# A change to a kernel

A Trainium2 kernel in Tile for eight cores. Each change is traced through the code before it is run; then its result is given, and at the end why.

## The inputs

From the reference program:

~~~python
D_MODEL = 1024
BATCH = 1
SEQ = 1024
DEPTH = 1
GRID_W = 64
N_HEADS = 8
HEAD_DIM = 64
ATTN_WIDTH = N_HEADS * HEAD_DIM
CONV_WIDTH = D_MODEL // 2
CONV_K = 3
WIN_ROWS_MAX = 8
WIN_COLS = 16
Q_COL_BLOCK = 16
KEY_COL_SPAN = 32
D_FF = 4 * D_MODEL
EPS = 1e-6
NEG_INF = -1e30
PROJ_SPLITS = [ATTN_WIDTH, ATTN_WIDTH, ATTN_WIDTH, CONV_WIDTH, CONV_WIDTH, CONV_WIDTH, D_MODEL]
PROJ_WIDTH = 3 * ATTN_WIDTH + 3 * CONV_WIDTH + 2 * D_MODEL
kernel_name = "hybrid_natten2d_shortconv_gated_encoder"
_drawn_inputs = setup_float32
def setup_float32(seed: int = 0) -> dict:
    key = jax.random.key(0)
    ks = jax.random.split(key, 16)
    f32 = jnp.float32
    def nrm(k, shape, scale):
        return jax.random.normal(k, shape, f32) * scale
    return {
        "x": nrm(ks[0], (BATCH, SEQ, D_MODEL), 1.0),
        "norm1_g": 1.0 + nrm(ks[1], (DEPTH, D_MODEL), 0.02),
        "w_in": nrm(ks[2], (DEPTH, D_MODEL, PROJ_WIDTH), D_MODEL ** -0.5),
        "q_norm_g": 1.0 + nrm(ks[3], (DEPTH, HEAD_DIM), 0.02),
        "k_norm_g": 1.0 + nrm(ks[4], (DEPTH, HEAD_DIM), 0.02),
        "rpb": nrm(ks[5], (DEPTH, N_HEADS, 2 * WIN_ROWS_MAX - 1, 2 * WIN_COLS - 1), 0.5),
        "conv_w": nrm(ks[6], (DEPTH, CONV_K, CONV_WIDTH), CONV_K ** -0.5),
        "w_attn_branch": nrm(ks[7], (DEPTH, ATTN_WIDTH, D_MODEL), ATTN_WIDTH ** -0.5),
        "w_conv_branch": nrm(ks[8], (DEPTH, CONV_WIDTH, D_MODEL), CONV_WIDTH ** -0.5),
        "w_o": nrm(ks[9], (DEPTH, D_MODEL, D_MODEL), D_MODEL ** -0.5),
        "norm2_g": 1.0 + nrm(ks[10], (DEPTH, D_MODEL), 0.02),
        "w_mlp_in": nrm(ks[11], (DEPTH, D_MODEL, D_FF), D_MODEL ** -0.5),
        "w_mlp_out": nrm(ks[12], (DEPTH, D_FF, D_MODEL), D_FF ** -0.5),
    }
def setup_float32(seed=0):
    import zlib
    import numpy as np
    out = dict(_drawn_inputs(seed))
    spreads = {}
    factors = {'norm1_g': 2.842, 'q_norm_g': 22.906, 'k_norm_g': 28.354, 'norm2_g': 12.19, 'rpb': 34.065}
    for name, (base, spread) in spreads.items():
        noise = np.random.default_rng([zlib.crc32(name.encode()), seed]).standard_normal(out[name].shape)
        drawn = base * np.exp(spread * noise) if base else spread * noise
        out[name] = __import__('jax').numpy.asarray(drawn.astype(out[name].dtype))
    for name, factor in factors.items():
        out[name] = (out[name] * factor).astype(out[name].dtype)
    return out
def setup_inputs():
    return {k: jnp.asarray(v).astype(jnp.bfloat16) for k, v in setup_float32(0).items()}
~~~

## The kernel

This version passes the check below.

~~~python
import contextlib
from concourse import bass, mybir
from concourse.libnrt import (
    PhysicalAddress,
    get_dma_mask_from_physical,
    logical_to_physical_core_id,
)
BF = mybir.dt.bfloat16
F32 = mybir.dt.float32
ALU = mybir.AluOpType
ACT = mybir.ActivationFunctionType
AX = mybir.AxisListType
PSUM = bass.MemoryType.PSUM
DRAM = bass.MemoryType.DRAM
GROUP = [list(range(8))]
ARMS = 256
EPS = 1e-6
NEG = -1e30
def input_shard_spec():
    eight = ("core_a", "core_b", "hbm")
    return {
        "x": (None, eight, None),
        "rpb": (None, eight, None, None),
        "conv_w": (None, None, eight),
        "w_mlp_in": (None, None, "hbm"),
        "w_mlp_out": (None, "hbm", None),
    }
def phys(arm, rank):
    lg = arm.logical - arm.logical % 8 + rank
    return logical_to_physical_core_id(lg, arm.node_id_4, trn_type="TRN2")
def bits(mask):
    return [e for e in range(16) if mask >> e & 1]
def kernel(tc, ins, outs):
    nc = tc.nc
    with contextlib.ExitStack() as es:
        build(tc, nc, ins, outs, es)
def build(tc, nc, ins, outs, es):
    x = ins["x"][0]
    w_in = ins["w_in"][0]
    out = outs[0][0]
    w_mi = ins["w_mlp_in"][0]
    w_mo = ins["w_mlp_out"][0]
    cst = es.enter_context(tc.tile_pool(name="cst", bufs=1))
    wts = es.enter_context(tc.tile_pool(name="wts", bufs=1))
    act = es.enter_context(tc.tile_pool(name="act", bufs=1))
    wrk = es.enter_context(tc.tile_pool(name="wrk", bufs=2))
    sml = es.enter_context(tc.tile_pool(name="sml", bufs=4))
    dram = es.enter_context(tc.tile_pool(name="scr", bufs=1, space=DRAM))
    ps = es.enter_context(tc.tile_pool(name="ps", bufs=8, space=PSUM))
    E = mybir.EngineType
    man = contextlib.ExitStack()
    man.enter_context(tc.manual_schedule(engines={E.PE, E.Activation, E.DVE, E.Pool, E.SP}))
    xall = act.tile([128, 4, 8, 256], BF, name="xall")
    msall3 = act.tile([128, 8, 2], F32, name="msall")
    msall = msall3[:, :, 0]
    rs = msall3[:, :, 1]
    oown = act.tile([128, 8, 64], BF, name="oown")
    yown = act.tile([128, 4, 128], BF, name="yown")
    npeer = act.tile([128, 8, 128], BF, name="npeer")
    prec = act.tile([128, 1024], BF, name="prec")
    chunks = ((0, 256), (256, 512), (512, 768), (768, 1024))
    gaths = []
    for i, (c0, c1) in enumerate(chunks):
        gath = act.tile([128, 8, c1 - c0], BF, name=f"gath{i}")
        gaths.append(gath)
    cc = es.enter_context(
        tc.collective(
            replica_groups=GROUP,
            shared_outs=[xall[:], msall3[:], oown[:], yown[:], npeer[:], prec[:]] + [g[:] for g in gaths],
            sems=15,
        )
    )
    xo = cst.tile([128, 1024], BF, name="xo")
    nc.sync.dma_start(xo[:, 0:512], x[:, 0:512])
    nc.sync.dma_start(xo[:, 512:1024], x[:, 512:1024])
    pr1 = cst.tile([8, 128], BF, name="pr1")
    prm = cst.tile([24, 128], BF, name="prm")
    prq = cst.tile([2, 128], BF, name="prq")
    rp = cst.tile([15, 128], BF, name="rp")
    warm = cst.tile([128, 512], BF, name="warm")
    nc.vector.memset(warm[:], 0.0)
    nc.vector.memset(rp[:], 0.0)
    nc.vector.memset(prq[:], 0.0)
    nc.vector.memset(prm[:], 0.0)
    warm1 = cst.tile([128, 1], BF, name="warm1")
    nc.vector.memset(warm1[:], 1.0)
    onesb = cst.tile([128, 128], BF, name="onesb")
    nc.vector.memset(onesb[:], 1.0)
    onesf = cst.tile([64, 128], F32, name="onesf")
    nc.vector.memset(onesf[:], 1.0)
    mhalf = cst.tile([128, 8], F32, name="mhalf")
    nc.vector.memset(mhalf[:], -0.5)
    tiny = cst.tile([128, 1], F32, name="tiny")
    nc.vector.memset(tiny[:], 0.0)
    pid_sp = nc.sync.partition_id()
    pid_act = nc.scalar.partition_id()
    wqkv = wts.tile([128, 8, 192], BF, name="wqkv")
    wcv = wts.tile([128, 8, 192], BF, name="wcv")
    src = w_in[:, 0:3072].rearrange("(k p) (s n) -> p k s n", p=128, s=6)
    for i in range(6):
        k, g = i // 3 * 4, i % 3
        eng = nc.scalar if i % 2 == 0 else nc.sync
        pid = pid_act if i % 2 == 0 else pid_sp
        eng.dma_start(wqkv[:, k : k + 4, g * 64 : g * 64 + 64], src[:, k : k + 4, g, bass.ds(pid * 64, 64)])
    dummy = cst.tile([128, 1], F32, name="dummy")
    nc.scalar.activation(dummy[:], tiny[:], ACT.Exp)
    idf = cst.tile([128, 128], F32, name="idf")
    nc.gpsimd.memset(idf[:], 0.0)
    nc.gpsimd.affine_select(out=idf[:], in_=idf[:], compare_op=ALU.not_equal, fill=1.0, base=0, pattern=[[-1, 128]], channel_multiplier=1)
    nc.gpsimd.dma_start(pr1[:], ins["norm1_g"][0].rearrange("(k p) -> k p", p=128))
    nc.gpsimd.dma_start(rp[:, 48:79], ins["rpb"][0, 0])
    idb = cst.tile([128, 128], BF, name="idb")
    nc.vector.tensor_copy(idb[:], idf[:])
    wscr = dram.tile([15, 128], BF, name="wscr")
    def keep_warm(n):
        pw = ps.tile([128, 512], F32, name="ps")
        for _ in range(n):
            nc.tensor.matmul(pw[:], warm[:, 0:128], warm[:], start=True, stop=True)
    keep_warm(4)
    xoT = act.tile([128, 8, 128], BF, name="xoT")
    for h in range(4):
        pu = ps.tile([128, 2, 128], BF, name="ps")
        for k in range(2):
            nc.tensor.transpose(pu[:, k, :], xo[:, (h * 2 + k) * 128 : (h * 2 + k + 1) * 128], idb[:])
        nc.vector.tensor_copy(xoT[:, 2 * h : 2 * h + 2, :], pu[:])
    keep_warm(2)
    pp0 = ps.tile([128, 8], BF, name="ps")
    nc.tensor.transpose(pp0[:], pr1[:], idb[0:8, 0:8])
    keep_warm(5)
    g1 = cst.tile([128, 8], F32, name="g1")
    nc.vector.tensor_copy(g1[:], pp0[:])
    junk2 = cst.tile([128, 512], BF, name="junk2")
    ssa = cst.tile([128, 1], F32, name="ssa")
    ssb = cst.tile([128, 1], F32, name="ssb")
    msb = cst.tile([128, 1], F32, name="msb")
    mro = cst.tile([128, 2], F32, name="mro")
    rso = mro[:, 1:2]
    def gather_part(h):
        inc = cc.remote_dma_broadcast_einops(
            xall[:, h], xoT[:, h * 2 : h * 2 + 2, :].rearrange("p k n -> p (k n)"), remote_sem=cc.sems[(8, 9, 13, 14)[h]], repeat="R p f -> S p R f"
        )
        cc.wait_inc(cc.sems[(8, 9, 13, 14)[h]], inc, acquire=[xall[:, h]])
    gather_part(0)
    nc.gpsimd.dma_start(prq[0:1, 0:64], ins["q_norm_g"][0:1])
    nc.gpsimd.dma_start(prq[1:2, 0:64], ins["k_norm_g"][0:1])
    gather_part(1)
    nc.gpsimd.dma_start(wscr[:], rp[:])
    msk = cst.tile([128, 64], F32, name="msk")
    mskb = cst.tile([128, 64], BF, name="mskb")
    nc.gpsimd.memset(msk[:], 0.0)
    for h in (0, 64):
        nc.gpsimd.affine_select(out=msk[h : h + 64, 0:48], in_=msk[h : h + 64, 0:48], compare_op=ALU.is_ge, fill=NEG, base=8, pattern=[[1, 48]], channel_multiplier=-1)
    nc.vector.tensor_tensor_reduce(junk2[:], xo[:, 0:512], xo[:, 0:512], 1.0, 0.0, ALU.mult, ALU.add, ssb[:])
    for k in range(2):
        nc.vector.tensor_scalar(wqkv[:, k, :], wqkv[:, k, :], g1[:, k : k + 1], None, ALU.mult)
    nc.vector.tensor_tensor_reduce(junk2[:], xo[:, 512:1024], xo[:, 512:1024], 1.0, ssb[:], ALU.mult, ALU.add, ssa[:])
    nc.vector.tensor_scalar(mro[:, 0:1], ssa[:], 1.0 / 1024, EPS, ALU.mult, ALU.add)
    gather_part(2)
    nc.gpsimd.tensor_tensor(rso, mro[:, 0:1], mhalf[:, 0:1], ALU.pow)
    diag = cst.tile([128, 128], BF, name="diag")
    for k in range(2, 6):
        nc.vector.tensor_scalar(wqkv[:, k, :], wqkv[:, k, :], g1[:, k : k + 1], None, ALU.mult)
    inc = cc.remote_dma_broadcast_einops(msall3[:], mro[:], remote_sem=cc.sems[10], repeat="R p f -> S p R f")
    cc.wait_inc(cc.sems[10], inc, acquire=[msall3[:]])
    tok0 = cst.tile([128, 1], F32, name="tok0")
    sent0 = nc.gpsimd.memset(tok0[:], 0.0).ins
    flip = cst.tile([64, 128], BF, name="flip")
    nc.gpsimd.memset(flip[:], 0.0)
    nc.gpsimd.affine_select(out=flip[:].rearrange("p (a b) -> p a b", a=2), in_=flip[:].rearrange("p (a b) -> p a b", a=2), compare_op=ALU.not_equal, fill=1.0, base=-63, pattern=[[0, 2], [1, 64]], channel_multiplier=1)
    for h in (0, 64):
        nc.gpsimd.affine_select(out=msk[h : h + 64, 16:64], in_=msk[h : h + 64, 16:64], compare_op=ALU.is_ge, fill=NEG, base=7 - 16, pattern=[[-1, 48]], channel_multiplier=1)
    gather_part(3)
    tok1 = cst.tile([128, 1], F32, name="tok1")
    sent = nc.gpsimd.memset(tok1[:], 0.0).ins
    toep = cst.tile([64, 15, 64], BF, name="toep")
    wap = wscr[:]
    nc.gpsimd.dma_start(toep[:], bass.AP(wap.tensor, wap.offset, [[1, 64], [128, 15], [1, 64]]))
    nc.gpsimd.dma_start(prm[18:21, 0:64], ins["conv_w"][0])
    nc.gpsimd.dma_start(prm[8:16, :], ins["norm2_g"][0].rearrange("(k p) -> k p", p=128))
    loads = []
    def wload(dst, srcap, after=None):
        ins_ = nc.sync.dma_start(dst, srcap).ins
        lag = 3 if 38 <= len(loads) <= 44 else 4
        dep = after if after is not None else (loads[-lag] if len(loads) >= lag else None)
        if dep is not None:
            tc.add_manual_dep(ins_, dep.name, mybir.DependencyInfo(mybir.DependencyClass.Sync, mybir.DependencyReason.DATA))
        loads.append(ins_)
    for k in range(8):
        wload(
            wcv[:, k, :].rearrange("p (s j) -> p s j", s=3),
            src[:, k, 3:6, bass.ds(pid_sp * 64, 64)],
            after=sent0 if k < 4 else sent,
        )
    wgt = wts.tile([128, 8, 2048], BF, name="wgt")
    gsrc = w_in[:, 3072:5120].rearrange("(k p) n -> p k n", p=128)
    wa = wts.tile([128, 4, 1024], BF, name="wa")
    wc = wts.tile([128, 4, 1024], BF, name="wc")
    wo = wts.tile([128, 8, 1024], BF, name="wo")
    wmi = wts.tile([128, 8, 2048], BF, name="wmi")
    for c in (2, 3, 0, 1):
        for h in range(2):
            f = c * 512 + h * 256
            for k in (0, 4):
                wload(wgt[:, k : k + 4, f : f + 256], gsrc[:, k : k + 4, f : f + 256])
    for dst, nm in ((wc, "w_conv_branch"), (wa, "w_attn_branch")):
        bsrc = ins[nm][0].rearrange("(k p) n -> p k n", p=128)
        for k in range(4):
            wload(dst[:, k, :], bsrc[:, k, :])
    osrc = ins["w_o"][0].rearrange("(k p) n -> p k n", p=128)
    for k in range(8):
        wload(wo[:, k, :], osrc[:, k, :])
    misrc = w_mi.rearrange("(k p) n -> p k n", p=128)
    for h in range(8):
        for k in (0, 4):
            wload(wmi[:, k : k + 4, h * 256 : h * 256 + 256], misrc[:, k : k + 4, h * 256 : h * 256 + 256])
    uT = act.tile([128, 8, 128], BF, name="uT")
    rb = cst.tile([128, 128], F32, name="rb")
    def row_scale():
        prb = ps.tile([128, 512], F32, name="ps")
        nc.tensor.matmul(prb[:, 0:128], onesb[:], diag[:], start=True, stop=True)
        nc.scalar.copy(rb[:], prb[:, 0:128])
    def own_norm(ks):
        for k in ks:
            nc.vector.scalar_tensor_tensor(uT[:, k, :], xoT[:, k, :], g1[:, k : k + 1], rb[:], ALU.mult, ALU.mult)
    pg = cst.tile([128, 24], F32, name="pg")
    g2 = pg[:, 8:16]
    cwf = pg[0:64, 18:21]
    gqk = cst.tile([64, 1], F32, name="gqk")
    grow = cst.tile([128, 64], F32, name="grow")
    dg = cst.tile([64, 64], F32, name="dg")
    def qk_gain():
        pq0 = ps.tile([128, 2], BF, name="ps")
        nc.tensor.transpose(pq0[:], prq[:], idb[0:2, 0:2])
        gg = cst.tile([128, 2], F32, name="gg")
        nc.vector.tensor_copy(gg[:], pq0[:])
        nc.vector.scalar_tensor_tensor(gqk[:], gg[0:64, 0:1], 8.0, gg[0:64, 1:2], ALU.mult, ALU.mult)
        nc.vector.tensor_scalar(dg[:], idf[0:64, 0:64], gqk[:], None, ALU.mult)
    def qk_gain_rows():
        pq1 = ps.tile([128, 512], F32, name="ps")
        nc.tensor.matmul(pq1[:, 0:64], onesf[:], dg[:], start=True, stop=True)
        nc.scalar.copy(grow[:], pq1[:, 0:64])
    def small_vectors():
        pq0 = ps.tile([128, 24], BF, name="ps")
        nc.tensor.transpose(pq0[:], prm[:], idb[0:24, 0:24])
        nc.vector.tensor_copy(pg[:], pq0[:])
    btab = cst.tile([128, 16, 64], BF, name="btab")
    bint = cst.tile([128, 9, 64], BF, name="bint")
    def bias_table():
        for d0, dn in ((0, 8), (8, 7)):
            pt = ps.tile([128, 8, 64], F32, name="ps")
            nc.tensor.matmul(pt[:, 0:dn, :], flip[:], toep[:, d0 : d0 + dn, :], start=True, stop=False)
            nc.tensor.matmul(pt[:, 0:dn, :], idb[:], mskb[:].unsqueeze(1).to_broadcast([128, dn, 64]), start=False, stop=True)
            for h in (0, 1):
                sl = slice(64 * h, 64 * h + 64)
                nc.scalar.copy(btab[sl, d0 + h : d0 + h + dn, :], pt[sl, 0:dn, :])
    def bias_inner():
        nc.gpsimd.tensor_copy(bint[0:64, 0:8, :], btab[0:64, 3:11, :])
        nc.gpsimd.tensor_copy(bint[64:128, 1:9, :], btab[64:128, 4:12, :])
    rs2 = cst.tile([128, 8], F32, name="rs2")
    em = cst.tile([128, 8], F32, name="em")
    vt = act.tile([128, 8, 64], BF, name="vt")
    qT = act.tile([64, 1024], BF, name="qT")
    kT = act.tile([64, 1024], BF, name="kT")
    zT = act.tile([64, 1026], BF, name="zT")
    cT = act.tile([64, 1024], BF, name="cT")
    hold = {}
    def xs(t, k):
        return xall[:, k // 2, t, (k % 2) * 128 : (k % 2 + 1) * 128]
    def qkv(t2, h):
        if h == 0:
            hold["j", t2] = ps.tile([128, 2, 256], F32, name="ps")
        pj = hold["j", t2]
        for i in range(2):
            for k in range(2 * h, 2 * h + 2):
                nc.tensor.matmul(pj[:, i, 0:192], xs(2 * t2 + i, k), wqkv[:, k, :], start=i == 0 and k == 0, stop=i == 1 and k == 7)
    def qkv_e(t2):
        pj = hold["j", t2]
        sq = wrk.tile([128, 2, 128], F32, name="sq", bufs=4)
        nc.scalar.activation(sq[:], pj[:, :, 0:128], ACT.Square)
        s2 = sml.tile([128, 4], F32, name="s2")
        nc.vector.tensor_reduce(s2[:], sq[:].rearrange("p i (a b) -> p (i a) b", a=2), axis=AX.X, op=ALU.add)
        m2 = sml.tile([128, 2, 2], F32, name="m2")
        nc.vector.tensor_tensor(
            m2[:],
            s2[:].rearrange("p (i a) -> p i a", a=2),
            em[:, 2 * t2 : 2 * t2 + 2].unsqueeze(2).to_broadcast([128, 2, 2]),
            ALU.add,
        )
        r2 = sml.tile([128, 4], F32, name="r2")
        nc.gpsimd.tensor_tensor(r2[:], m2[:].rearrange("p i a -> p (i a)"), mhalf[:, 0:4], ALU.pow)
        hold["r", t2] = r2
    def qkv_v(t2):
        pj = hold["j", t2]
        for i in range(2):
            t = 2 * t2 + i
            nc.scalar.mul(vt[:, t, :], pj[:, i, 128:192], rs[:, t : t + 1])
    def qkv_e2(t2):
        pj = hold["j", t2]
        r2 = hold["r", t2]
        qk = wrk.tile([128, 2, 128], BF, name="qk", bufs=4)
        nc.vector.tensor_tensor(
            qk[:, :, 0:64],
            pj[:, :, 0:64],
            r2[:].rearrange("p (i a) -> p i a", a=2)[:, :, 0:1].to_broadcast([128, 2, 64]),
            ALU.mult,
        )
        for i in range(2):
            nc.vector.scalar_tensor_tensor(qk[:, i, 64:128], pj[:, i, 64:128], r2[:, 2 * i + 1 : 2 * i + 2], grow[:], ALU.mult, ALU.mult)
        hold["k", t2] = qk
    def qkv_t(t2):
        qk = hold["k", t2]
        ts = slice(t2 * 256, t2 * 256 + 256)
        pq = ps.tile([128, 2, 128], BF, name="ps")
        for i in range(2):
            nc.tensor.transpose(pq[:, i, :], qk[:, i, :], idb[:])
        nc.vector.tensor_copy(qT[:, ts], pq[0:64].rearrange("p a b -> p (a b)"))
        nc.vector.tensor_copy(kT[:, ts], pq[64:128].rearrange("p a b -> p (a b)"))
    def cv(t):
        pj = ps.tile([128, 512], F32, name="ps")
        for k in range(8):
            nc.tensor.matmul(pj[:, 0:192], xs(t, k), wcv[:, k, :], start=k == 0, stop=k == 7)
        hold["p", t] = pj[:, 0:192]
    def cv_pair(t2, h):
        if h == 0:
            pj = ps.tile([128, 2, 256], F32, name="ps")
            for i in range(2):
                hold["p", 2 * t2 + i] = pj[:, i, 0:192]
        for i in range(2):
            for k in range(4 * h, 4 * h + 4):
                nc.tensor.matmul(hold["p", 2 * t2 + i], xs(2 * t2 + i, k), wcv[:, k, :], start=i == 0 and k == 0, stop=i == 1 and k == 7)
    def cv_e(t):
        pj = hold["p", t]
        cm = wrk.tile([128, 64], F32, name="cm", bufs=4)
        nc.scalar.mul(cm[:], pj[:, 64:128], rs2[:, t : t + 1])
        cz = wrk.tile([128, 128], BF, name="cz", bufs=4)
        nc.scalar.mul(cz[:, 0:64], pj[:, 0:64], rs[:, t : t + 1])
        hold["c", t] = cz, cm
    def cv_z(t):
        pj = hold["p", t]
        cz, cm = hold["c", t]
        nc.vector.tensor_tensor(cz[:, 64:128], pj[:, 128:192], cm[:], ALU.mult)
    def cv_t(t):
        cz, _ = hold["c", t]
        pz = ps.tile([128, 128], BF, name="ps")
        nc.tensor.transpose(pz[:], cz[:], idb[:])
        nc.scalar.copy(cT[:, t * 128 : (t + 1) * 128], pz[0:64, :])
        nc.scalar.copy(zT[:, 1 + t * 128 : 129 + t * 128], pz[64:128, :])
    osend = act.tile([128, 8, 64], BF, name="osend")
    att = {}
    def geom(p):
        r = 2 * p
        return r, 4 <= r <= 10, min(max(r - 4, 0), 8)
    def att_s(p):
        r, inner, s = geom(p)
        n = 576 if inner else 512
        q = qT[:, p * 128 : (p + 1) * 128]
        sb = wrk.tile([128, 576], F32, name="sb")
        pa = ps.tile([128, 512], F32, name="ps")
        nc.tensor.matmul(pa[:], q, kT[:, s * 64 : s * 64 + 512], start=True, stop=True)
        mx = sml.tile([128, 1], F32, name="mx")
        if inner:
            pb = ps.tile([128, 512], F32, name="ps")
            nc.tensor.matmul(pb[:, 0:64], q, kT[:, s * 64 + 512 : s * 64 + 576], start=True, stop=True)
            bias = bint[:].rearrange("p a b -> p (a b)")
            m0 = sml.tile([128, 1], F32, name="m0")
            nc.vector.tensor_tensor_reduce(sb[:, 0:512], pa[:], bias[:, 0:512], -1.0, 3.0e38, ALU.add, ALU.min, m0[:])
            nc.vector.tensor_tensor_reduce(sb[:, 512:576], pb[:, 0:64], bias[:, 512:576], -1.0, m0[:], ALU.add, ALU.min, mx[:])
        else:
            d0 = s - r + 7
            bias = btab[:, d0 : d0 + 8, :].rearrange("p a b -> p (a b)")
            nc.vector.tensor_tensor_reduce(sb[:, 0:512], pa[:], bias, -1.0, 3.0e38, ALU.add, ALU.min, mx[:])
        att[p] = sb, mx, n
    def att_e(p):
        sb, mx, n = att[p]
        pe = wrk.tile([128, 576], BF, name="pe")
        ls = sml.tile([128, 1], F32, name="ls")
        nc.scalar.activation(pe[:, 0:n], sb[:, 0:n], ACT.Exp, bias=mx[:], scale=-1.0, accum_out=ls[:])
        att[p] = (pe, ls)
    def att_t(p):
        r, inner, s = geom(p)
        pe, ls = att[p]
        pt = ps.tile([128, 5, 128], BF, name="ps")
        pT = wrk.tile([128, 5, 128], BF, name="pT")
        for b in range(4):
            nc.tensor.transpose(pt[:, b, :], pe[:, b * 128 : (b + 1) * 128], idb[:])
        if inner:
            nc.tensor.transpose(pt[0:64, 4, :], pe[:, 512:576], idb[:])
        nc.vector.tensor_copy(pT[:, 0:4, :], pt[:, 0:4, :])
        if inner:
            nc.vector.tensor_copy(pT[0:64, 4, :], pt[0:64, 4, :])
        rl = sml.tile([128, 1], F32, name="rl")
        nc.vector.reciprocal(rl[:], ls[:])
        att[p] = (pT, rl)
    def att_o(p):
        r, inner, s = geom(p)
        pT, rl = att[p]
        po = ps.tile([128, 512], F32, name="ps")
        for b in range(4):
            nc.tensor.matmul(po[:, 0:64], pT[:, b, :], vt[:, s // 2 + b, :], start=b == 0, stop=b == 3 and not inner)
        if inner:
            nc.tensor.matmul(po[:, 0:64], pT[0:64, 4, :], vt[0:64, s // 2 + 4, :], start=False, stop=True)
        nc.scalar.mul(osend[:, p, :], po[:, 0:64], rl[:])
    gt = act.tile([128, 16, 128], BF, name="gt")
    gps = {}
    def gate(i):
        g = (i + 8) % 16
        j = i % 2
        if j == 0:
            gps[0] = ps.tile([128, 2, 128], F32, name="ps")
        pg_ = gps[0]
        c = g * 128
        for k in range(8):
            nc.tensor.matmul(pg_[:, j, :], wgt[:, k, c : c + 128], uT[:, k, :], start=k == 0, stop=k == 7)
        if j == 1:
            nc.scalar.activation(gt[:, g - 1 : g + 1, :], pg_[:], ACT.Tanh, scale=0.5)
    ysend = act.tile([64, 8, 128], BF, name="ysend")
    yf = ysend[:].rearrange("p a b -> p (a b)")
    def conv_steps(o, e):
        n = e - o
        ca = wrk.tile([64, n], F32, name="da", bufs=1)
        cb = wrk.tile([64, n], F32, name="db", bufs=1)
        return [
            lambda: nc.vector.tensor_scalar(ca[:], zT[:, o:e], cwf[:, 0:1], None, ALU.mult),
            lambda: nc.vector.scalar_tensor_tensor(cb[:], zT[:, o + 1 : e + 1], cwf[:, 1:2], ca[:], ALU.mult, ALU.add),
            lambda: nc.vector.scalar_tensor_tensor(ca[:], zT[:, o + 2 : e + 2], cwf[:, 2:3], cb[:], ALU.mult, ALU.add),
            lambda: nc.vector.tensor_tensor(yf[:, o:e], ca[:], cT[:, o:e], ALU.mult),
        ]
    def conv_pool(o, e):
        n = e - o
        ca = wrk.tile([64, 512], F32, name="ca")
        cb = wrk.tile([64, 512], F32, name="cb", bufs=1)
        cd = wrk.tile([64, 512], F32, name="cd", bufs=1)
        nc.gpsimd.tensor_scalar(ca[:, 0:n], zT[:, o:e], cwf[:, 0:1], None, ALU.mult)
        nc.gpsimd.tensor_scalar(cb[:, 0:n], zT[:, o + 1 : e + 1], cwf[:, 1:2], None, ALU.mult)
        nc.gpsimd.tensor_scalar(cd[:, 0:n], zT[:, o + 2 : e + 2], cwf[:, 2:3], None, ALU.mult)
        nc.gpsimd.tensor_tensor(ca[:, 0:n], ca[:, 0:n], cb[:, 0:n], ALU.add)
        nc.gpsimd.tensor_tensor(cb[:, 0:n], ca[:, 0:n], cd[:, 0:n], ALU.add)
        nc.gpsimd.tensor_tensor(yf[:, o:e], cb[:, 0:n], cT[:, o:e], ALU.mult)
    def wcv_scale(ks, on_pool):
        for k in ks:
            if on_pool:
                nc.gpsimd.tensor_scalar(wcv[:, k, :], wcv[:, k, :], g1[:, k : k + 1], None, ALU.mult)
            else:
                nc.vector.tensor_scalar(wcv[:, k, :], wcv[:, k, :], g1[:, k : k + 1], None, ALU.mult)
    for t2 in range(4):
        qkv(t2, 0)
    nc.vector.tensor_scalar(diag[:], idb[:], rso, None, ALU.mult)
    row_scale()
    own_norm(range(4))
    for k in range(6, 8):
        nc.vector.tensor_scalar(wqkv[:, k, :], wqkv[:, k, :], g1[:, k : k + 1], None, ALU.mult)
    nc.vector.memset(bint[0:64, 8, :], NEG)
    nc.vector.memset(bint[64:128, 0, :], NEG)
    nc.vector.reciprocal(rs2[:], msall)
    nc.vector.tensor_scalar(em[:], msall, 64 * EPS, None, ALU.mult)
    nc.vector.memset(zT[:, 0:1], 0.0)
    nc.vector.memset(zT[:, 1025:1026], 0.0)
    own_norm(range(4, 8))
    for t2 in range(4):
        qkv(t2, 1)
    qk_gain()
    nc.vector.tensor_copy(mskb[:], msk[:])
    for t2 in range(4):
        qkv(t2, 2)
    for t2 in range(4):
        qkv(t2, 3)
    wcv_scale((0, 1), False)
    qkv_e(0)
    wcv_scale((2, 3), False)
    cv_pair(0, 0)
    qkv_e(1)
    qkv_e(2)
    wcv_scale((4,), False)
    qkv_e(3)
    qk_gain_rows()
    qkv_v(0)
    bias_table()
    cv_pair(1, 0)
    qkv_e2(0)
    wcv_scale((5, 6, 7), False)
    qkv_e2(1)
    qkv_t(0)
    gates_left = list(range(16))
    def fill(n):
        for _ in range(min(n, len(gates_left))):
            gate(gates_left.pop(0))
    cv_pair(0, 1)
    qkv_t(1)
    fill(1)
    qkv_v(1)
    cv_e(0)
    cv_e(1)
    cv_z(0)
    cv_z(1)
    bias_inner()
    def send_y():
        for arm in tc.SwitchCoreId([mybir.EngineType.Pool], n=ARMS):
            me = arm.logical % 8
            taken = 0
            transfers = []
            order = sorted(range(8), key=lambda d: len(bits(get_dma_mask_from_physical(arm.pa.phys, phys(arm, d)))))
            for d in order:
                free = bits(get_dma_mask_from_physical(arm.pa.phys, phys(arm, d)) & ~taken)[:2]
                mask = sum(1 << e for e in free)
                taken |= mask
                pa = PhysicalAddress.from_phys(phys(arm, d))
                transfers.append(
                    bass.RemoteDMATransfer(
                        dma_engine_mask=mask,
                        src=bass.Src(ysend[:, d, :]),
                        dst=bass.Dst(yown[64 * (me % 2) : 64 * (me % 2) + 64, me // 2, :], rid=pa.rid, pnc=pa.pnc, write_sem=cc.sems[0].sem),
                    )
                )
            cc.remote_dma_fused(transfers, local_sem=cc.sems[11])
        cc.wait_inc(cc.sems[0], 16, acquire=[yown[:]])
    cvs = {0: (4,), 1: (5,), 2: (6,), 3: (7,)}
    evs = {1: (2, 3), 2: (4,), 3: (5, 6), 4: (7,)}
    fills = (1, 1, 1, 0, 2, 2, 2, 2)
    steps = []
    for p in range(8):
        att_s(p)
        if p == 0:
            qkv_e2(2)
            small_vectors()
        for t in evs.get(p, ()):
            cv_e(t)
        att_e(p)
        if p < 2:
            qkv_v(p + 2)
        if p == 0:
            qkv_e2(3)
        for t in evs.get(p, ()):
            cv_z(t)
        if p == 0:
            cv_pair(1, 1)
        for t in cvs.get(p, ()):
            cv(t)
        fill(fills[p])
        if p > 1:
            att_o(p - 2)
        if p > 0:
            att_t(p - 1)
        for f in steps[:2]:
            f()
        del steps[:2]
        if p == 6:
            send_y()
        if p == 0:
            cv_t(0)
            cv_t(1)
        for t in evs.get(p, ()):
            cv_t(t)
        if p < 2:
            qkv_t(p + 2)
        if p == 2:
            conv_pool(0, 512)
        if p == 3:
            conv_pool(512, 640)
        if p == 4:
            steps = conv_steps(640, 1024)
    fill(1)
    att_o(6)
    att_t(7)
    fill(1)
    att_o(7)
    inc = cc.remote_dma_broadcast_einops(oown[:], osend[:], remote_sem=cc.sems[1], rearrange="R P S F -> S P R F")
    cc.wait_inc(cc.sems[1], inc, acquire=[oown[:]])
    cc.wait_inc(cc.sems[11], 16, acquire_for_writing=[ysend[:]], block_collective=True)
    tok = cst.tile([128, 1], F32, name="tok")
    sent2 = nc.gpsimd.memset(tok[:], 0.0).ins
    wmo = wts.tile([128, 16, 1024], BF, name="wgt")
    mosrc = w_mo.rearrange("(k p) n -> p k n", p=128)
    for k in range(16):
        wload(wmo[:, k, :], mosrc[:, k, :], after=sent2 if k < 4 else None)
    mg = act.tile([128, 8, 128], BF, name="ysend")
    mb = []
    for g in range(2):
        pyb = ps.tile([128, 4, 128], F32, name="ps")
        for j in range(4):
            c = (g * 4 + j) * 128
            for k in range(4):
                nc.tensor.matmul(pyb[:, j, :], wc[:, k, c : c + 128], yown[:, k, :], start=k == 0, stop=k == 3)
        m = wrk.tile([128, 4, 128], F32, name="ca")
        nc.vector.scalar_tensor_tensor(m[:], gt[:, 8 + g * 4 : 12 + g * 4, :], 1.0, pyb[:], ALU.add, ALU.mult)
        mb.append(m)
    fill(1)
    oT = act.tile([128, 4, 128], BF, name="oT")
    pt = ps.tile([128, 8, 128], BF, name="ps")
    of = oown[:].rearrange("p a b -> p (a b)")
    for b in range(4):
        nc.tensor.transpose(pt[:, b, :], of[:, b * 128 : (b + 1) * 128], idb[:])
    nc.vector.tensor_copy(oT[:], pt[:, 0:4, :])
    fill(16)
    for g in range(4):
        pya = ps.tile([128, 2, 128], F32, name="ps")
        for j in range(2):
            c = (g * 2 + j) * 128
            for k in range(4):
                nc.tensor.matmul(pya[:, j, :], wa[:, k, c : c + 128], oT[:, k, :], start=k == 0, stop=k == 3)
        ma = wrk.tile([128, 2, 128], F32, name="sq", bufs=4)
        nc.vector.scalar_tensor_tensor(ma[:], gt[:, g * 2 : g * 2 + 2, :], 1.0, pya[:], ALU.add, ALU.mult)
        eng = nc.vector if g % 2 else nc.gpsimd
        eng.tensor_tensor(mg[:, g * 2 : g * 2 + 2, :], ma[:], mb[g // 2][:, g % 2 * 2 : g % 2 * 2 + 2, :], ALU.add)
    x1 = act.tile([128, 8, 128], BF, name="qT")
    n1 = act.tile([128, 8, 128], BF, name="kT")
    sq1 = act.tile([128, 8, 128], BF, name="zT")
    def by_halves(banks, w, rhs):
        for half in range(2):
            for b, bank in enumerate(banks):
                for j in range(4):
                    c = (b * 4 + j) * 128
                    for k in range(4 * half, 4 * half + 4):
                        nc.tensor.matmul(bank[:, j, :], w[:, k, c : c + 128], rhs[:, k, :], start=j == 0 and k == 0, stop=j == 3 and k == 7)
    pos = []
    for g in range(2):
        po = ps.tile([128, 4, 128], F32, name="ps")
        pos.append(po)
    by_halves(pos, wo, mg)
    for g in range(2):
        gs = slice(g * 4, g * 4 + 4)
        nc.vector.scalar_tensor_tensor(x1[:, gs, :], pos[g][:], 0.5, xoT[:, gs, :], ALU.mult, ALU.add)
        for k in range(g * 4, g * 4 + 4):
            if k % 2:
                nc.scalar.mul(n1[:, k, :], x1[:, k, :], g2[:, k : k + 1])
            else:
                nc.vector.tensor_scalar(n1[:, k, :], x1[:, k, :], g2[:, k : k + 1], None, ALU.mult)
        nc.gpsimd.tensor_tensor(sq1[:, gs, :], x1[:, gs, :], x1[:, gs, :], ALU.mult)
    n_pair = 16
    for arm in tc.SwitchCoreId([mybir.EngineType.Pool], n=ARMS):
        me = arm.logical % 8
        pa = PhysicalAddress.from_phys(phys(arm, me ^ 1))
        mask = get_dma_mask_from_physical(arm.pa.phys, phys(arm, me ^ 1))
        assert len(bits(mask)) == n_pair
        cc.remote_dma(npeer[:], n1[:], remote_sem=cc.sems[2], pid=pa.pnc, routing_id=pa.rid, dma_engine_mask=mask)
    cc.wait_inc(cc.sems[2], n_pair, acquire=[npeer[:]])
    def relu2(ph, h, g):
        rl = wrk.tile([128, 4, 128], F32, name="sb")
        nc.vector.tensor_scalar(rl[:], ph[:], 0.0, None, ALU.max)
        nc.scalar.activation(h[:, g * 4 : g * 4 + 4, :], rl[:], ACT.Square)
    def mlp_in(n, h):
        phs = []
        for g in range(2):
            ph = ps.tile([128, 4, 128], F32, name="ps")
            phs.append(ph)
        by_halves(phs, wmi, n)
        for g in range(2):
            relu2(phs[g], h, g)
        for g in range(2, 4):
            ph = ps.tile([128, 4, 128], F32, name="ps")
            for j in range(4):
                c = (g * 4 + j) * 128
                for k in range(8):
                    nc.tensor.matmul(ph[:, j, :], wmi[:, k, c : c + 128], n[:, k, :], start=k == 0, stop=k == 7)
            relu2(ph, h, g)
    ho = wts.tile([128, 16, 128], BF, name="wa")
    hp = wts.tile([128, 16, 128], BF, name="wo")
    mlp_in(n1, ho)
    pm = ps.tile([128, 512], F32, name="ps")
    for k in range(8):
        nc.tensor.matmul(pm[:, 0:1], sq1[:, k, :], warm1[:], start=k == 0, stop=k == 7)
    msq = sml.tile([128, 1], F32, name="msq")
    nc.vector.tensor_scalar(msq[:], pm[:, 0:1], 1.0 / 1024, EPS, ALU.mult, ALU.add)
    rr = cst.tile([128, 1], F32, name="rr")
    nc.vector.reciprocal(rr[:], msq[:])
    px = ps.tile([128, 1024], BF, name="ps")
    for k in range(8):
        nc.tensor.transpose(px[:, k * 128 : (k + 1) * 128], x1[:, k, :], idb[:])
    x1t = cst.tile([128, 1024], BF, name="xo")
    nc.scalar.copy(x1t[:], px[:])
    mlp_in(npeer, hp)
    psend = act.tile([128, 1024], BF, name="cT")
    for c in range(2):
        pp = ps.tile([128, 512], F32, name="ps")
        for k in range(16):
            nc.tensor.matmul(pp[:], hp[:, k, :], wmo[:, k, c * 512 : (c + 1) * 512], start=k == 0, stop=k == 15)
        nc.scalar.copy(psend[:, c * 512 : (c + 1) * 512], pp[:])
    for arm in tc.SwitchCoreId([mybir.EngineType.Pool], n=ARMS):
        me = arm.logical % 8
        pa = PhysicalAddress.from_phys(phys(arm, me ^ 1))
        mask = get_dma_mask_from_physical(arm.pa.phys, phys(arm, me ^ 1))
        cc.remote_dma(prec[:], psend[:], remote_sem=cc.sems[3], pid=pa.pnc, routing_id=pa.rid, dma_engine_mask=mask)
    cc.wait_inc(cc.sems[3], n_pair, acquire=[prec[:]])
    rx = wts.tile([128, 1024], F32, name="wc")
    for c0, c1 in ((0, 512), (512, 1024)):
        nc.vector.scalar_tensor_tensor(rx[:, c0:c1], prec[:, c0:c1], rr[:], x1t[:, c0:c1], ALU.mult, ALU.add)
    root = pid_sp == 0
    man.close()
    es.enter_context(tc.manual_schedule(engines={E.PE, E.Activation, E.DVE, E.Pool}))
    stores = []
    for i, (c0, c1) in enumerate(chunks):
        pp = ps.tile([128, 512], F32, name="ps")
        for k in range(16):
            nc.tensor.matmul(pp[:, 0 : c1 - c0], ho[:, k, :], wmo[:, k, c0:c1], start=k == 0, stop=k == 15)
        gath = gaths[i]
        nc.vector.scalar_tensor_tensor(gath[:, 0, :], pp[:, 0 : c1 - c0], rr[:], rx[:, c0:c1], ALU.mult, ALU.add)
        sem = cc.sems[4 + i]
        for arm in tc.SwitchCoreId([mybir.EngineType.Pool], n=ARMS):
            me = arm.logical % 8
            if me:
                pa = PhysicalAddress.from_phys(phys(arm, 0))
                mask = get_dma_mask_from_physical(arm.pa.phys, phys(arm, 0))
                cc.remote_dma(gath[:, me, :], gath[:, 0, :], remote_sem=sem, pid=pa.pnc, routing_id=pa.rid, dma_engine_mask=mask, local_sem=cc.sems[12])
                if i == len(chunks) - 1:
                    cc.wait_inc(cc.sems[12], len(chunks) * len(bits(mask)), acquire_for_writing=[g[:] for g in gaths], block_collective=True)
            else:
                total = sum(len(bits(get_dma_mask_from_physical(phys(arm, r), arm.pa.phys))) for r in range(1, 8))
                cc.wait_inc(sem, total, acquire=[gath[:]])
        st = nc.sync.dma_start(out[:, c0:c1].rearrange("(r p) n -> p r n", p=128), gath[:], cond=root).ins
        for other in stores:
            tc.declare_no_dep(st, other, reason="other columns of the output")
        stores.append(st)
~~~

## The check

Each version is built for the chip and then run in the instruction-level simulator with its race detector on. The run must end, and the outputs must be finite and agree with the reference within bounds. A version can fail by a data race, a semaphore race, a deadlock, NaN or inf, wrong values, a read of memory that it has not written, or a refusal by the build. The simulator fills memory that was never written with NaN and refuses most reads of bytes that still belong to an earlier tile. Tile gives a tile its slot at its first write; tiles of one tag take their slots in the order in which the code first writes them, while other ready work may be reordered; a deadlock over slots is found when the kernel is built.

## Change 1, to the kernel above

~~~diff
--- before.py
+++ after.py
@@ -111,6 +111,9 @@
     nc.gpsimd.dma_start(rp[:, 48:79], ins["rpb"][0, 0])
     idb = cst.tile([128, 128], BF, name="idb")
     nc.vector.tensor_copy(idb[:], idf[:])
+    btab = cst.tile([128, 16, 64], BF, name="btab")
+    nc.vector.memset(btab[:, 0, :], 0.0)
+    nc.vector.memset(btab[:, 15, :], 0.0)
     wscr = dram.tile([15, 128], BF, name="wscr")
     def keep_warm(n):
         pw = ps.tile([128, 512], F32, name="ps")
@@ -164,17 +167,14 @@
     cc.wait_inc(cc.sems[10], inc, acquire=[msall3[:]])
     tok0 = cst.tile([128, 1], F32, name="tok0")
     sent0 = nc.gpsimd.memset(tok0[:], 0.0).ins
-    flip = cst.tile([64, 128], BF, name="flip")
-    nc.gpsimd.memset(flip[:], 0.0)
-    nc.gpsimd.affine_select(out=flip[:].rearrange("p (a b) -> p a b", a=2), in_=flip[:].rearrange("p (a b) -> p a b", a=2), compare_op=ALU.not_equal, fill=1.0, base=-63, pattern=[[0, 2], [1, 64]], channel_multiplier=1)
     for h in (0, 64):
         nc.gpsimd.affine_select(out=msk[h : h + 64, 16:64], in_=msk[h : h + 64, 16:64], compare_op=ALU.is_ge, fill=NEG, base=7 - 16, pattern=[[-1, 48]], channel_multiplier=1)
     gather_part(3)
     tok1 = cst.tile([128, 1], F32, name="tok1")
     sent = nc.gpsimd.memset(tok1[:], 0.0).ins
-    toep = cst.tile([64, 15, 64], BF, name="toep")
     wap = wscr[:]
-    nc.gpsimd.dma_start(toep[:], bass.AP(wap.tensor, wap.offset, [[1, 64], [128, 15], [1, 64]]))
+    for h in (0, 1):
+        nc.gpsimd.dma_start(btab[64 * h : 64 * h + 64, h : h + 15, :], bass.AP(wap.tensor, wap.offset + 63, [[-1, 64], [128, 15], [1, 64]]))
     nc.gpsimd.dma_start(prm[18:21, 0:64], ins["conv_w"][0])
     nc.gpsimd.dma_start(prm[8:16, :], ins["norm2_g"][0].rearrange("(k p) -> k p", p=128))
     loads = []
@@ -243,16 +243,9 @@
         pq0 = ps.tile([128, 24], BF, name="ps")
         nc.tensor.transpose(pq0[:], prm[:], idb[0:24, 0:24])
         nc.vector.tensor_copy(pg[:], pq0[:])
-    btab = cst.tile([128, 16, 64], BF, name="btab")
     bint = cst.tile([128, 9, 64], BF, name="bint")
     def bias_table():
-        for d0, dn in ((0, 8), (8, 7)):
-            pt = ps.tile([128, 8, 64], F32, name="ps")
-            nc.tensor.matmul(pt[:, 0:dn, :], flip[:], toep[:, d0 : d0 + dn, :], start=True, stop=False)
-            nc.tensor.matmul(pt[:, 0:dn, :], idb[:], mskb[:].unsqueeze(1).to_broadcast([128, dn, 64]), start=False, stop=True)
-            for h in (0, 1):
-                sl = slice(64 * h, 64 * h + 64)
-                nc.scalar.copy(btab[sl, d0 + h : d0 + h + dn, :], pt[sl, 0:dn, :])
+        nc.vector.tensor_tensor(btab[:], btab[:], mskb[:].unsqueeze(1).to_broadcast([128, 16, 64]), ALU.add)
     def bias_inner():
         nc.gpsimd.tensor_copy(bint[0:64, 0:8, :], btab[0:64, 3:11, :])
         nc.gpsimd.tensor_copy(bint[64:128, 1:9, :], btab[64:128, 4:12, :])
@@ -313,8 +306,12 @@
         pq = ps.tile([128, 2, 128], BF, name="ps")
         for i in range(2):
             nc.tensor.transpose(pq[:, i, :], qk[:, i, :], idb[:])
-        nc.vector.tensor_copy(qT[:, ts], pq[0:64].rearrange("p a b -> p (a b)"))
-        nc.vector.tensor_copy(kT[:, ts], pq[64:128].rearrange("p a b -> p (a b)"))
+        if t2 < 2:
+            nc.scalar.copy(qT[:, ts], pq[0:64].rearrange("p a b -> p (a b)"))
+            nc.scalar.copy(kT[:, ts], pq[64:128].rearrange("p a b -> p (a b)"))
+        else:
+            nc.vector.tensor_copy(qT[:, ts], pq[0:64].rearrange("p a b -> p (a b)"))
+            nc.vector.tensor_copy(kT[:, ts], pq[64:128].rearrange("p a b -> p (a b)"))
     def cv(t):
         pj = ps.tile([128, 512], F32, name="ps")
         for k in range(8):
@@ -470,21 +467,22 @@
     cv_pair(0, 0)
     qkv_e(1)
     qkv_e(2)
-    wcv_scale((4,), False)
-    qkv_e(3)
     qk_gain_rows()
     qkv_v(0)
+    cv_pair(1, 0)
+    wcv_scale((4,), False)
+    qkv_e2(0)
+    qkv_e(3)
+    wcv_scale((5, 6, 7), False)
+    cv_pair(0, 1)
+    qkv_t(0)
+    qkv_e2(1)
+    cv_pair(1, 1)
     bias_table()
-    cv_pair(1, 0)
-    qkv_e2(0)
-    wcv_scale((5, 6, 7), False)
-    qkv_e2(1)
-    qkv_t(0)
     gates_left = list(range(16))
     def fill(n):
         for _ in range(min(n, len(gates_left))):
             gate(gates_left.pop(0))
-    cv_pair(0, 1)
     qkv_t(1)
     fill(1)
     qkv_v(1)
@@ -515,7 +513,7 @@
         cc.wait_inc(cc.sems[0], 16, acquire=[yown[:]])
     cvs = {0: (4,), 1: (5,), 2: (6,), 3: (7,)}
     evs = {1: (2, 3), 2: (4,), 3: (5, 6), 4: (7,)}
-    fills = (1, 1, 1, 0, 2, 2, 2, 2)
+    fills = (1, 2, 0, 0, 2, 2, 2, 2)
     steps = []
     for p in range(8):
         att_s(p)
@@ -531,8 +529,6 @@
             qkv_e2(3)
         for t in evs.get(p, ()):
             cv_z(t)
-        if p == 0:
-            cv_pair(1, 1)
         for t in cvs.get(p, ()):
             cv(t)
         fill(fills[p])
~~~

### Trace

1. The hunks, in the diff's order.
 - `btab` moves up to just after `idb`. DVE memsets cover slots 0 and 15 on all 128 partitions.
 - `flip` (Pool memset and select) and `toep` with its DMA go. Two Pool DMAs now fill `btab[64h:64h+64, h:h+15, :]` from `wscr`, with offset 63 and a row step of -1.
 - The old `btab` tile call goes. `bias_table` becomes one DVE add of `mskb`, and its two "ps" tiles and four ACT copies vanish.
 - `qkv_t` copies `qT` and `kT` on ScalarE for t2 = 0 and 1.
 - `wcv_scale`, `qkv_e(3)`, `cv_pair(1, 0)`, `qkv_t(0)`, `cv_pair(0, 1)`, `cv_pair(1, 1)` and `bias_table` are reordered.
 - `fills` becomes (1, 2, 0, 0, ...), and the `cv_pair(1, 1)` inside the loop is gone.

2. Does the new DMA give the same table? Formerly `toep[p, d, j]` = wscr[d, p+j], and `flip` is 1 where p + b = 63. Row b of either half was therefore wscr[d, 63-b+j], placed in slot d+h. The new source address is 63 - b + 128d + j. For b = 0, d = 0, j = 0 it is element 63. For b = 63, d = 0, j = 0 it is 0. For b = 0, d = 14, j = 63 it is 63 + 1792 + 63 = 1918, inside the 15·128 = 1920 elements. For b = 20, d = 7, j = 20 it is column 63, the centre of `rp[:, 48:79]`. The values are identical and every address is in bounds.

3. Is the negative step legal? It lies in the DRAM source's outer dimension, and the innermost run is 64 contiguous elements (128 bytes). The SBUF side takes its partitions from dim 0, and slots h to h+14 are contiguous in each row. No dtype cast is involved. The Trainium skill states no sign rule for the step of a DRAM-side DMA pattern. Both sides have 64 as the slowest dimension. Each DMA has 64·15 = 960 source runs, so descriptor counts stay small. No printed line refuses it, though a builder check that is not printed remains the residual risk.

4. Ordering of those DMAs. The chain is `rp` memset (DVE), `rp[:, 48:79]` DMA, `nc.gpsimd.dma_start(wscr[:], rp[:])`, then the two reads. The skill's DMA page says that one queue does not order dependent DMAs; a completion semaphore must. `wscr` is a Tile DRAM tile, and the hand-built pattern still names `wap.tensor`, so a read-after-write dependency is recorded on it. The range read is 0 to 1918, all of which the write covers. The two DMAs write disjoint partitions, 0-63 and 64-127. The slots they share with the memsets (0 on the lower half, 15 on the upper) are write-after-write on the tracked tile `btab`.

5. Are all bytes of `btab` written before the full-width add? Lower partitions get slots 0-14 from the DMA and slot 15 from `memset(btab[:, 15, :], 0.0)`. Upper partitions get slots 1-15 from the DMA and slot 0 from the other memset. The add over `[128, 16, 64]` therefore meets no unwritten byte.

6. The add itself. `mskb[:].unsqueeze(1).to_broadcast([128, 16, 64])` matches the shape of `btab`. Both inputs are in SBUF and start at partition 0, so they share a start quadrant. The output pattern equals the first input's, one element to one element. `mskb` is written by `nc.vector.tensor_copy(mskb[:], msk[:])` after `qk_gain()`, before `bias_table` on DVE. `msk` is finished on Pool by the loop before `gather_part(3)`. Rounding is a bf16 sum computed in fp32 and stored as bf16, which is what the PSUM path delivered: a masked entry is -1e30 and the others are unchanged.

7. Readers of the table. `bias_inner` (Pool) follows `bias_table` in code and reads slots 3-10 and 4-11. For the edges, p = 0 gives d0 = 7 (slots 7-14), p = 1 gives 5, p = 6 gives 3 and p = 7 gives 1. All of these come after the add.

8. PSUM slots, eight of tag "ps", counted as live tiles in code order. `qkv(t2, 0)` opens j0-j3 (4), with `prb` and `pq0` transient. `cv_pair(0, 0)` opens c0 (5), and `qk_gain_rows` is transient (6). `cv_pair(1, 0)` opens c1 (6). `qkv_e2(0)` ends j0, because `qkv_v(0)` came earlier (5). `qkv_t(0)` and `qkv_t(1)` are transient (6). `fill(1)` opens a gate tile (6: j1, j2, j3, c0, c1, gate). `qkv_v(1)` ends j1, and `cv_z(1)` ends c0 (4). At p = 0 `att_s` peaks at 5, j2 ends, `cv(4)` opens and gate 1 closes the gate tile. At p = 1 j3 and c1 end. The peak is 6 of 8.

9. Could a strict rotation of slots deadlock instead? In such a rotation c1 would take j0's slot and `pq` of `qkv_t(0)` would take j1's. The new ACT copies of `pq` precede `qkv_v(1)`, j1's last ACT reader, so that would be a cycle. In the kernel before the change the second `pt` of `bias_table` would have taken j1's slot in the same way, with its ACT copies also ahead of `qkv_v(1)`. That kernel builds, so slots are not taken in strict rotation but from those that are free. With 6 live, a free one exists.

10. Cross-engine order. PE's `cv_pair(0, 1)` needs wcv k = 4..7, scaled by `wcv_scale((4,), False)` and `wcv_scale((5, 6, 7), False)`, both ahead of it. DVE reaches the second after `qkv_e2(0)` (needs `grow` and Pool's `r2`) and `qkv_e(3)` (needs ACT's Square). None of these needs a later PE instruction. `qkv_t(0)` needs only `qkv_e2(0)`. The add on DVE needs the Pool DMAs, which are issued before Pool's first `r2` power. No cycle appears.

11. `cv_pair(1, 1)` earlier: its bank c1 was begun by `cv_pair(1, 0)` with `start` only at i = 0, k = 0. The other matmuls in between go to other banks, so c1's bits stay intact, and `stop` falls at i = 1, k = 7. `cv_e(2)` still reads at p = 1.

12. ScalarE copies `pq[64:128]` to partitions 0-63 of `kT`. The output is bf16 in SBUF, and `cv_t` does the same partition shift from `pz[64:128, :]`. One engine reads `pq`, after both transposes.

13. Gates: 1 + (1+2+0+0+2+2+2+2) = 10 within these calls against 1 + (1+1+1+0+8) = 12 before, as first summed. Corrected: the new loop sums to 1+2+8 = 11 and the old to 1+1+1+8 = 11, so both give 12 with the early `fill(1)`. The parity of gate pairs at the tail is unchanged. SBUF shrinks by `flip` and `toep`.

14. Weighing: no fault was found. The riskiest new access is the reversed read of `wscr`. Its bounds (0 to 1918) and the tracked tensor `wap.tensor` close it for values and ordering, and the memsets of slots 0 and 15 close the unwritten read. The forecast is a pass, with some doubt left for an unprinted builder rule on negative steps.

Verdict before the run: it passes the check (chance of passing: 78 in 100).

### Result

The version was refused by the build.

~~~text
ValueError: I-261: neuron-cc cannot compile the DMA traced at kernel.py:203. Its source access pattern on wscr_177 is [[-1, 64], [128, 15], [1, 64]] ([step, count] in elements, after Bass reshaped it to match the other side), starting at element 63. Dim 0 has a step of -1, and only a later dim may step backwards through DRAM. Issue one DMA for each step of dim 0, or copy in forward order and reorder afterwards (a matmul with a flipped identity reverses the partitions of finite values).
~~~

## Trying a fix

The message refuses the source pattern on `wscr` [[-1, 64], [128, 15], [1, 64]] from element 63: dim 0 steps by -1, and only a later DRAM dim may step backwards. The change's loop over `h` builds it twice, since partition b of `btab` needs wscr[d, 63-b+j] and dim 0 is b. Step 3 called that step legal. No other printed DMA steps backwards. The repair must supply the same shift with a forward step and keep the direct fill. If row d of `rp` is stored 64 times at pitch 128, element 63 + 127b + 8192d + j is copy b of row d, column 63-b+j. Dim 0 then steps by 127. This avoids 128 separate DMAs, and it leaves `flip` and its matmuls removed, which a reordering afterwards would bring back.

~~~diff
--- before.py
+++ after.py
@@ -115,5 +115,5 @@
     nc.vector.memset(btab[:, 0, :], 0.0)
     nc.vector.memset(btab[:, 15, :], 0.0)
-    wscr = dram.tile([15, 128], BF, name="wscr")
+    wscr = dram.tile([15, 64, 128], BF, name="wscr")
     def keep_warm(n):
         pw = ps.tile([128, 512], F32, name="ps")
@@ -148,5 +148,5 @@
     nc.gpsimd.dma_start(prq[1:2, 0:64], ins["k_norm_g"][0:1])
     gather_part(1)
-    nc.gpsimd.dma_start(wscr[:], rp[:])
+    nc.gpsimd.dma_start(wscr[:], rp[:].unsqueeze(1).to_broadcast([15, 64, 128]))
     msk = cst.tile([128, 64], F32, name="msk")
     mskb = cst.tile([128, 64], BF, name="mskb")
@@ -175,5 +175,5 @@
     wap = wscr[:]
     for h in (0, 1):
-        nc.gpsimd.dma_start(btab[64 * h : 64 * h + 64, h : h + 15, :], bass.AP(wap.tensor, wap.offset + 63, [[-1, 64], [128, 15], [1, 64]]))
+        nc.gpsimd.dma_start(btab[64 * h : 64 * h + 64, h : h + 15, :], bass.AP(wap.tensor, wap.offset + 63, [[127, 64], [64 * 128, 15], [1, 64]]))
     nc.gpsimd.dma_start(prm[18:21, 0:64], ins["conv_w"][0])
     nc.gpsimd.dma_start(prm[8:16, :], ins["norm2_g"][0].rearrange("(k p) -> k p", p=128))
~~~

Every step of the source is now positive. The last element read is 63 + 63·127 + 14·8192 + 63 = 122815, below 15·64·128 = 122880, and column 63-b+j stays within 0 to 126 of its copy. The write repeats only its source and has 960 runs of 256 bytes. New risks are the zero step on the SBUF side of a DMA and a fault in the reordered projections that the refusal hid. Both seem small. Chance of passing: 84 in 100.

The patched version passed the check.

The pass confirms that a forward step over repeated rows gives a table within the check's bounds, and that the rest of change 1 brings no second fault the check can see; the patched version was not run on a chip. The patch cures the fault. It gives up the compact scratch: `wscr` grows from 1920 to 122880 elements, and its write from 15 rows to 960. Both loads of `btab` come from the one line in the loop, and its forward step gives the right table only with the repeated rows that the other two changed lines provide.

## Why change 1 failed

The rule that decides comes from the message: a DMA may step backwards through DRAM only in a dim after dim 0. Partition b needs the window that starts one element before that of partition b - 1, so a direct read of single rows must step back in the partition dim. Before the change the load of `toep` stepped forward by 1 in dim 0, and `flip` reversed the rows on the TensorE, so no DMA ran backwards.

On a chip. The build refuses this version, so no program exists and nothing reaches a chip.

The trace in hindsight. Step 3 went wrong. It asked the right question and answered: "No printed line refuses it, though a builder check that is not printed remains the residual risk." It took the lack of a printed refusal as leave to proceed, and step 14 closed the access on bounds and dependency tracking, which concern values and order, not legality.

The printed code did give a hint: the original loaded `wscr` with a dim 0 step of +1 and spent `flip` and a matmul on reversing the rows and placing them on both halves of the partitions, a detour that a legal backward load would have made needless. That was a warning, not proof.

Step 2's address arithmetic is right. The message of the refused build says nothing of the slots or the engine order. The patched version keeps that code as change 1 left it and passed, so the conclusions of steps 8 and 10, a free slot and no cycle, hold for the check. The pass also agrees with step 9, that slots are not taken in strict rotation, though it does not show how a free one is chosen.

To carry over. When a change adds a DMA that steps backwards through DRAM, check which dim carries the negative step: the message refuses one in dim 0, and correct bounds do not make it legal. Storing each row repeatedly turns the backward shift into a forward step of one less than the pitch.
